# A change to a kernel

A Trainium2 kernel in raw Bass. Each change is traced through the code before it is run; then its result is given, and at the end why.

## The inputs

From the reference program:

~~~python
D_MODEL = 1024
BATCH = 1
SEQ = 512
DEPTH = 2
NORM_EPS = 1e-6
D_FF = 2816
D_MIX = D_MODEL
MLA_HEADS = 8
MLA_NOPE_DIM = 64
MLA_ROPE_DIM = 32
MLA_V_DIM = 64
MLA_QK_DIM = MLA_NOPE_DIM + MLA_ROPE_DIM
MLA_Q_RANK = 256
MLA_KV_RANK = 128
MLA_WIDTH = MLA_HEADS * MLA_V_DIM
ROPE_THETA = 10000.0
Q_BLOCK = 128
CONV_WIDTH = D_MIX // 4
CONV_KERNEL = 31
HY_WIDTH = D_MIX - MLA_WIDTH - CONV_WIDTH
HY_ORDER = 2
HY_SHORT_KERNEL = 3
HY_EMB_DIM = 33
HY_FILTER_DIM = 64
HY_FAST_DECAY_PCT = 0.3
HY_SLOW_DECAY_PCT = 1.5
HY_DECAY_TARGET = 1e-2
HY_FILTER_OUT = HY_ORDER * 2 * HY_WIDTH
IN_MLA_Q = MLA_Q_RANK
IN_MLA_KV = MLA_KV_RANK
IN_MLA_KPE = MLA_ROPE_DIM
IN_CONV = 2 * CONV_WIDTH
IN_HY = (HY_ORDER + 1) * HY_WIDTH
OFF_Q = 0
OFF_KV = OFF_Q + IN_MLA_Q
OFF_KPE = OFF_KV + IN_MLA_KV
OFF_CONV = OFF_KPE + IN_MLA_KPE
OFF_HY = OFF_CONV + IN_CONV
IN_COLS = OFF_HY + IN_HY
DEPTH_2 = 1
MEM_LEN = 256
HEAD_DIM = 64
NSA_HEADS = 16
NSA_KV_GROUPS = 4
CMP_LEN = 32
CMP_STRIDE = 16
def setup_inputs(seed=0):
    out = dict(first_inputs(seed))
    for name, value in second_inputs(seed + 1).items():
        if name != "x":
            out[name + "_2"] = value
    return out
def setup_inputs(seed=0):
    import zlib
    import numpy as np
    out = dict(_drawn_inputs(seed))
    spreads = {}
    factors = {'conv_ln_b': 2.895,
     'hy_filt_freq': 5.54,
     'g_mix_2': 3.128,
     'cmp_pos_k_2': 64.0,
     'cmp_pos_v_2': 64.0,
     'b_rg_a_2': 33.855,
     'b_rg_i_2': 8.0,
     'g_mem_2': 8.0,
     'g_mlp_2': 10.204,
     'g_final_2': 8.065,
     'conv_b_2': 3.632}
    for name, (base, spread) in spreads.items():
        noise = np.random.default_rng([zlib.crc32(name.encode()), seed]).standard_normal(out[name].shape)
        drawn = base * np.exp(spread * noise) if base else spread * noise
        out[name] = __import__('jax').numpy.asarray(drawn.astype(out[name].dtype))
    for name, factor in factors.items():
        out[name] = (out[name] * factor).astype(out[name].dtype)
    return out
~~~

## The kernel

This version passes the check below. Parts that the changes do not touch are left out, as marked.

~~~python
import itertools
import math
from contextlib import ExitStack
import numpy as np
import concourse.bass as bass
from concourse import mybir
F32 = mybir.dt.float32
F32R = mybir.dt.float32r
I32 = mybir.dt.int32
ALU = mybir.AluOpType
ACT = mybir.ActivationFunctionType
AX = mybir.AxisListType
P = 128
T = 512
TB = T // P
D = 1024
KC = D // P
F = 2816
PARTS = (12, 10)
DEPTH = 2
# ... lines 21 to 31 left out
HD = 64
NCMP = (T - 32) // 16 + 1
CPAD = 32
# ... lines 35 to 56 left out
def column_places():
    at, places = 0, {}
    for layer in range(DEPTH):
# ... lines 60 to 63 left out
        places[name] = at
        at += n
    return places, at
def stream():
# ... lines 68 to 72 left out
    def ffn(parts, per):
        for part in parts:
            add(8, per * part)
            add(part, 8)
# ... lines 77 to 100 left out
    before = FIRST[s - 1] if s else 0
# ... lines 102 to 104 left out
class Walk:
# ... lines 106 to 108 left out
    def gemm(self):
        self.n += 1
        self.m += 1
        return self.n - 1, self.m - 1
# ... lines 113 to 116 left out
    def bank(self):
        self.m += 1
        return self.m - 1
def at_turn(base, per, i):
    return base if i is None else i * per + base
def build(nc, d):
    places, ncols = column_places()
    plan, _ = stream()
    ctx = ExitStack()
    with ctx:
# ... lines 127 to 129 left out
        K1 = 1024
        KB2 = T * 4
        X_AT, U_AT, RING_AT = 0, 16 * K1, 48 * K1
        H_AT = 96 * K1
        TMP_AT = 144 * K1
        ROPE_AT = 166 * K1
        SMALL_AT = 170 * K1
        x = place("x", [P, KC, T], F32, X_AT)
        u_hi = place("u_hi", [P, KC, T], F32R, U_AT)
        u_lo = place("u_lo", [P, KC, T], F32R, U_AT + 16 * K1)
# ... lines 140 to 144 left out
        sq = [place(f"sq{i}", [P, T], F32, TMP_AT + i * KB2) for i in range(2)]
        std = place("std", [P, T], F32, TMP_AT + 2 * KB2)
        rinv = place("rinv", [P, T], F32, TMP_AT + 3 * KB2)
        full = [place(f"full{i}", [P, T], F32, TMP_AT + (4 + i) * KB2) for i in range(3)]
# ... lines 149 to 152 left out
        cols = place("cols", [P, ncols], F32, SMALL_AT)
        at = SMALL_AT + (ncols * 4 + 31) // 32 * 32
        ident = place("ident", [P, P], F32, at)
        ones = place("ones", [P, P], F32, at + 512)
        rot = place("rot", [P, P], F32, at + 1024)
        mx, nb, sums, e0, ri = (place(name, [P, 8, 8], F32, at + 1536 + 256 * k)
# ... lines 159 to 163 left out
        R_AT = 175 * K1
        def mid(name, shape, at, dt=F32):
            return place(name, shape, dt, at)
# ... lines 167 to 207 left out
        w_qn = mid("w_qn", [P, 2, HEADS * NOPE], R_AT + 8 * K1)
        w_qr = mid("w_qr", [P, 2, HEADS * ROPE], R_AT + 12 * K1)
        w_kvb = mid("w_kvb", [P, 2, T], TMP_AT + 7 * KB2)
        w_extra = [[mid(f"w_extra_{part}{j}", [P, KC * P], R_AT + (16 + 8 * j + 4 * e) * K1, F32R)
                    for e, part in enumerate(("hi", "lo"))] for j in range(2)]
        pt = [mid(f"pt{i}", [P, 1, TB, P], R_AT + 2 * i * K1) for i in range(4)]
        y2 = mid("y2", [P, KC, T], R_AT)
        gm0 = mid("gm0", [P, 2, T], R_AT + 16 * K1)
        w_ra = mid("w_ra", [P, 2, KC, P], H_AT)
        xc = [mid(f"xc{i}", [P, T], H_AT + (8 + 2 * i) * K1) for i in range(2)]
        kx = mid("kx", [P, 2, MEM], H_AT + 12 * K1)
# ... lines 219 to 225 stand in the diff
        mem_lo = mid("mem_lo", [P, KC, MEM], H_AT + 37 * K1, F32R)
        qx = mid("qx", [P, 2, T], R_AT + 16 * K1)
        ox = mid("ox", [P, 2, T], R_AT + 28 * K1)
        w_xo = mid("w_xo", [P, 2, D], R_AT + 20 * K1)
        gm2 = sg[1]
        prob_x = [mid(f"prob_x{i}", [P, MEM], TMP_AT + 4 * KB2 + i * MEM * 4) for i in range(6)]
        ptx = [mid(f"ptx{i}", [P, 4, P], H_AT + (40 + 2 * i) * K1) for i in range(2)]
        q2 = mid("q2", [P, KC, T], H_AT)
        k2 = mid("k2", [P, 2, GROUPS, T], H_AT + 16 * K1)
        v2 = mid("v2", [P, 2, TB, 2, P], H_AT + 32 * K1)
        w_c1 = place("w_c1", [P, 8, SLOT], F32, RING_AT)[:, :, KC * P:SLOT].rearrange("p s (c n) -> p s c n", n=256)
        c_dup = mid("c_dup", [P, GROUPS, T], H_AT + 4 * K1)
# ... lines 238 to 254 left out
        ring = banks[0:4]
# ... lines 256 to 271 left out
        taken = [sem(f"taken{i}") for i in range(4)]
        sq_ready = sem("sq_ready")
        sq_used = sem("sq_used")
        sum_done = sem("sum_done")
        rinv_ready = sem("rinv_ready")
        gate_ready = sem("gate_ready")
        hid_full = sem("hid_full")
        u_full = sem("u_full")
# ... lines 280 to 284 left out
        vec_ready = sem("vec_ready")
        act_ready = sem("act_ready")
# ... lines 287 to 346 left out
        def col(name, layer, k, rows=P):
            c = places[(name, layer) if layer is not None else name] + k
            return cols[0:rows, c:c + 1]
# ... lines 350 to 353 left out
        def wait_taken(eng, m, i=None):
            eng.wait_ge(taken[m % 4], at_turn(m // 4 + 1, 1, i))
# ... lines 356 to 401 left out
        TURN, VALUES = 3, 4
# ... lines 403 to 432 left out
        def _(pool):
            n = layer = 0
            for k, first, count in plan:
                def split(j, i=None, dst=None, back=SPLIT):
# ... lines 437 to 440 left out
                    if i is not None:
                        pool.sem_inc(pool_tick, 1)
                    if i is not None or m >= SPLIT:
                        pool.wait_ge(gemm_done, at_turn(m - back + 1, RING, i))
                        if i is not None:
                            pool.sem_inc(pool_tick, 1)
# ... lines 447 to 449 left out
                    for q in range(PIECES):
                        part = slice(q * size, q * size + size)
                        ins = pool.tensor_tensor(lo[:, part], raw[:, part], hi[:, part].bitcast(F32), ALU.subtract)
                    ins.then_inc(w_split, 1)
                if (k, count) == (8, 8) and layer < DEPTH:
                    for j in range(2):
                        split(j)
                    pool.wait_ge(vec_ready, 3 + 15 * layer + 6)
# ... lines 458 to 473 left out
        def _(pe):
            w = Walk()
            def open_bank(m, i=None):
                if i is not None or m >= 4:
                    pe.wait_ge(taken[m % 4], at_turn(m // 4, 1, i))
                return ring[m % 4]
# ... lines 480 to 495 left out
            def norm(tiles, size=T, split=True, m=None):
                m = w.bank() if m is None else m
                out = open_bank(m)
                for c in range(tiles):
                    pe.wait_ge(sq_ready, w.sq + 1)
                    pe.matmul(out[:, 0:size], ones[:, :], sq[w.sq % 2][:, 0:size], start=(c == 0),
                              stop=(c == tiles - 1)).then_inc(sq_used, 1)
                    w.sq += 1
                w.full += tiles
                w.norm += 1
                if split:
                    w.split += tiles
            def norm_x(split=True):
                m = w.bank()
                w.sq += KC
                w.full += KC
                w.norm += 1
                if split:
                    w.split += KC
                square_sums(m)
            def square_sums(m):
# ... lines 517 to 522 stand in the diff
                    if j == 0 and behind_first is not None:
                        behind_first()
                with pe.Fori(1, count // 4) as i:
                    for j in range(4):
                        body(j, i)
                w.n += count
                w.m += count
            def ffn(parts, per, steps=None, layer=0):
                at = 0
                m_sums = w.bank()
                w.sq += KC
                w.full += KC
                w.norm += 1
                w.split += KC
                for p, part in enumerate(parts):
                    behind = (lambda: square_sums(m_sums)) if p == 0 else None
                    def up(j, i):
                        ready = u_arrives if i is None and j == 0 and p == 0 else None
                        multiply(w.n + j, open_bank(w.m + j, i)[:, :], KC, lambda c: u_hi[:, c, :],
                                 lambda c: u_lo[:, c, :], i, ready)
                    for count in steps[p] if steps else (per * part,):
                        looped(count, up, behind)
                        behind = None
                        if steps:
                            filter_products(layer, at)
                            at += 1
                    def down(j, i):
                        ready = (lambda c: pe.wait_ge(h_ready, w.hid + c + 1)) if i is None and j == 0 else None
                        multiply(w.n + j, open_bank(w.m + j, i)[:, :], part, lambda c: h_hi[:, c, :],
                                 lambda c: h_lo[:, c, :], i, ready)
                    looped(8, down)
                    w.hid += part
                    if steps and p == 0:
                        filter_products(layer, at)
                        at += 1
# ... lines 558 to 589 left out
            def attention(units, beside_slot):
                u0, p0 = w.unit, w.part
                for m in range(w.m - 4, w.m):
                    wait_taken(pe, m)
                for s in range(len(units) + VALUES):
# ... lines 595 to 614 left out
                    if s >= VALUES and (s - VALUES) % 2 == 1:
                        both = [(units[s - VALUES - 1 + e], u0 + s - VALUES - 1 + e) for e in range(2)]
# ... lines 617 to 635 left out
            def pairs(units):
                u0, p0 = w.unit, w.part
                steps = len(units) // 2
# ... lines 639 to 647 left out
                for s in range(steps + 2):
# ... lines 649 to 672 left out
                    def project(gap, gaps):
                        nonlocal at
                        end = FIRST[s] + CHUNKS[s] * (gap + 1) // gaps if s < steps else at
                        for g in range(at, end):
# ... lines 677 to 682 left out
                            bank = beside[b % 2]
# ... lines 684 to 762 left out
            def mixer(layer):
# ... lines 764 to 829 left out
                outs = [open_bank(m) for a, m in at["back", 0]]
# ... lines 831 to 877 left out
                def beside_slot(s):
# ... lines 879 to 885 left out
                    elif s == 7:
                        pe.wait_ge(act_ready, w.act + 6)
                    elif s == 12:
                        pe.wait_ge(vec_ready, v0 + 8)
                        sums_of_squares(banks[3])
                    elif s == 15:
                        pe.wait_ge(vec_ready, v0 + 11)
# ... lines 893 to 898 left out
                    elif s == 26:
                        pe.wait_ge(vec_ready, v0 + 13)
# ... lines 901 to 908 left out
                pe.wait_ge(vec_ready, v0 + 7)
# ... lines 910 to 949 left out
            pe.wait_ge(consts_in, 16 * 3)
            pe.wait_ge(vec_ready, 1)
            w.vec += 1
            w.loads += 2
            for layer in range(DEPTH):
                ffn(PARTS, 2, STEPS1, layer)
                if layer == 0:
                    w.vec += 2
# ... lines 958 to 968 stand in the diff
                if t == 0:
                    pe.wait_ge(small_in, 16 * w.loads)
                wait_taken(pe, w.m - 3)
                for k in range(2):
                    a, m = w.small()
                    pe.matmul(open_bank(m)[:, :], w_ra[:, k, t, :], xc[t % 2][:, :], start=True,
                              stop=True).then_inc(aux_done, 1)
                if t == 4:
                    pe.wait_ge(mem_squared, 1)
                    a, m = w.small()
                    out = open_bank(m)
# ... lines 980 to 1004 left out
            def cross(k):
                if k < 8:
                    hp, i = divmod(k, TB)
                    if k == 0:
                        for m in range(kx_ready - 5, kx_ready + 1):
                            wait_taken(pe, m)
                        pe.wait_ge(vec_ready, w.vec)
# ... lines 1012 to 1122 left out
        def _(act):
            w = Walk()
            def done(n, i=None):
                act.wait_ge(gemm_done, at_turn(n + 1, 4, i))
            def take(dst, src, m, func=ACT.Copy, **kw):
                return act.activation(dst, src, func, **kw).then_inc(taken[m % 4], 1)
# ... lines 1129 to 1131 left out
            def to_high(dst):
                act.wait_ge(u_full, w.full + 1)
                act.activation(dst, full[w.split % 3][:, 0:dst.shape[-1]], ACT.Copy).then_inc(u_hi_ready, 1)
                w.full += 1
                w.split += 1
            def norm(srcs, dim, ready, highs=None, size=T, between=None, m=None):
                for c, s in enumerate(srcs):
                    ready(c)
                    if w.sq >= 2:
                        act.wait_ge(sq_used, w.sq - 1)
                    act.activation(sq[w.sq % 2][:, 0:size], s, ACT.Square).then_inc(sq_ready, 1)
                    w.sq += 1
                if between is not None:
                    between()
                m = w.bank() if m is None else m
                act.wait_ge(sq_used, w.sq)
                if w.norm:
                    act.wait_ge(rinv_ready, w.norm)
                take(std[:, 0:size], ring[m % 4][:, 0:size], m, ACT.Sqrt, scale=1.0 / dim, bias=col("eps", None, 0))
                w.norm += 1
                if highs is None:
                    w.full += len(srcs)
                else:
                    for dst in highs:
                        to_high(dst)
            def norm_x(ready, scaled_later=False, split=True, over_operands=False):
                for c in range(KC):
                    ready(c)
                    if w.sq >= 2:
                        act.wait_ge(sq_used, w.sq - 1)
                    act.activation(sq[w.sq % 2][:, :], x[:, c, :], ACT.Square).then_inc(sq_ready, 1)
                    w.sq += 1
                    if scaled_later and not over_operands:
                        to_high(u_hi[:, c, :])
                if over_operands:
                    for c in range(KC):
                        to_high(u_hi[:, c, :])
                m = w.bank()
                w.sums += 1
                act.wait_ge(sum_done, w.sums)
                if w.norm:
                    act.wait_ge(rinv_ready, w.norm)
                take(std[:, :], ring[m % 4][:, :], m, ACT.Sqrt, scale=1.0 / D, bias=col("eps", None, 0))
                w.norm += 1
                if not split:
                    w.full += KC
                elif not scaled_later:
                    for c in range(KC):
                        to_high(u_hi[:, c, :])
            def high_tiles(a=0, b=KC):
                return [u_hi[:, c, :] for c in range(a, b)]
            def x_updated(c):
                wait_taken(act, w.m - KC + c)
# ... lines 1185 to 1188 left out
            def ffn(parts, per, steps=None, layer=0):
                at = 0
                for p, part in enumerate(parts):
                    first = 0
                    def chunk(i, c):
                        if per == 2:
                            wait_taken(act, w.m + 2 * c, i)
                            act.activation(sg[c % 2][:, :], full[c % 2][:, :], ACT.Silu).then_inc(gate_ready, 1)
                        else:
                            m = w.m + c
                            done(w.n + c, i)
                            act.activation(sg[c % 2][:, :], ring[m % 4][:, :], ACT.Relu)\
                               .then_inc(act_ready, 1)
                        act.wait_ge(hid_full, at_turn(w.hid + c + 1, 4 // per, i))
                        act.sem_inc(act_tick, 1)
                        dst = h_hi[:, first + c, :] if i is None else \
                            h_hi[:, bass.ds(i * (4 // per) + first + c, 1), :].rearrange("p o t -> p (o t)")
                        act.activation(dst, htmp[c % 2][:, :], ACT.Copy).then_inc(h_hi_ready, 1)
                    def turn(i):
                        for c in range(4 // per):
                            chunk(i, c)
                    for count in steps[p] if steps else (per * part,):
                        looped(count, 4, turn)
                        w.n += count
                        w.m += count
                        w.hid += count // per
                        first += count // per
                        if steps:
                            filter_sines(layer, at)
                            at += 1
                    if per == 1:
                        w.act += part
                    w.n += 8
                    w.m += 8
                    if steps and p == 0:
                        filter_sines(layer, at)
                        at += 1
# ... lines 1226 to 1270 left out
            def attention(units, beside_slot):
                u0, p0 = w.unit, w.part
                for s in range(len(units) + TURN):
# ... lines 1274 to 1284 left out
                    if s < len(units):
# ... lines 1286 to 1291 left out
                        act.activation(keep[:, 0:n], sc[:, 0, 0:n], ACT.Exp, bias=nb[:, j, 0:1],
                                       scale=u["scale"], accum_out=sums[:, j, 0:1]).then_inc(exp_done, 1)
# ... lines 1294 to 1297 left out
            def pairs(units):
                u0, p0, i0 = w.unit, w.part, w.item
                steps = len(units) // 2
                marks, m_out = {}, None
                turns = turns_before = 0
                for s in range(steps + 2):
# ... lines 1304 to 1333 left out
                    for e in range(2):
# ... lines 1335 to 1343 left out
                        if s < steps:
# ... lines 1345 to 1351 left out
                            for b in range(2):
                                act.activation(keep[b][:, 0:n_], sc[:, b, 0:n_], ACT.Exp, bias=nb[:, j, b:b + 1],
                                               scale=u["scale"], accum_out=sums[:, j, b:b + 1])\
# ... lines 1355 to 1361 left out
            def mixer(layer):
# ... lines 1363 to 1378 left out
                def square(src):
# ... lines 1380 to 1435 left out
                def deviation(src, used, dim):
                    act.wait_ge(sq_used, used)
                    act.wait_ge(rinv_ready, w.norm)
                    act.activation(std[:, :], src, ACT.Sqrt, scale=1.0 / dim, bias=col("eps", None, 0)).then_inc(root_in, 1)
                    w.norm += 1
                def high(c, src, full_at):
                    act.wait_ge(u_full, full_at)
                    act.activation(u_hi[:, c, :], src, ACT.Copy).then_inc(u_hi_ready, 1)
# ... lines 1444 to 1447 left out
                def beside_slot(s):
                    if s < 6:
                        h = s + 2
                        act.wait_ge(rope_put, 3 * layer + 3)
                        act.activation(q_all[NOPE:QK, h, :], htmp[h // 4][ROPE * (h % 4):ROPE * (h % 4) + ROPE, :],
                                       ACT.Copy).then_inc(act_ready, 1)
                    elif s in (8, 10):
                        act.wait_ge(vec_ready, v0 + 8 + (s - 8) // 2)
# ... lines 1456 to 1458 left out
                    elif s in (17, 18):
                        act.wait_ge(vec_ready, v0 + 12 + s - 17)
# ... lines 1461 to 1468 left out
                    elif s in (27, 28):
                        act.wait_ge(vec_ready, v0 + 14 + s - 27)
                        act.activation(y_conv[:, s - 27, :], y_conv[:, s - 27, :], ACT.Silu,
                                       bias=col("ln_b", layer, s - 27)).then_inc(act_ready, 1)
                    elif s == 29:
                        for t in range(2):
                            act.wait_ge(act_ready, w.act + 7 + t)
# ... lines 1476 to 1496 left out
            load_filter(0)
            act.wait_ge(consts_in, 16 * 3)
            w.vec += 1
            for layer in range(DEPTH):
                if layer:
                    load_filter(layer)
                norm_x((lambda c: None) if layer == 0 else x_updated, scaled_later=True)
                ffn(PARTS, 2, STEPS1, layer)
# ... lines 1505 to 1520 stand in the diff
                w.gemm()
                n, m = w.gemm()
                done(n)
                if t >= 2:
                    act.wait_ge(vec_ready, v0 + t - 1)
                take(gg[t % 2][:, :], ring[m % 4][:, :], m, ACT.Gelu_apprx_tanh)
                n, m = w.gemm()
                done(n)
                if t >= 1:
                    act.wait_ge(vec_ready, v0 + t)
                take(gm1[:, :], ring[m % 4][:, :], m, ACT.Sigmoid)
                for k, (dst, b) in enumerate(((rs, "b_a"), (isg, "b_i"))):
# ... lines 1533 to 1538 left out
                act.activation(th[:, :], rs[:, :], ACT.Tanh, scale=lamt[:, 7, t:t + 1]).then_inc(act_ready, 1)
                act.wait_ge(act_ready, w.act + 1)
                act.activation(sqt[:, :], th[:, :], ACT.Sqrt).then_inc(act_ready, 1)
# ... lines 1542 to 1549 left out
                elif t == 3:
                    act.wait_ge(mem_in, 16)
                    act.activation(mem_sq[:, :, :], mem_t[:, :, :], ACT.Square).then_inc(mem_squared, 1)
# ... lines 1553 to 1560 left out
            act.wait_ge(vec_ready, w.vec)
# ... lines 1562 to 1576 left out
            def cross(k):
# ... lines 1578 to 1584 left out
                if k < 8:
                    for e in range(2):
# ... lines 1587 to 1590 left out
                        act.activation(prob_x[x_ % 6][:, :], score_x[e][:, 0:MEM], ACT.Exp, bias=nb[:, x_ % 8, 0:1],
                                       scale=HD ** -0.5, accum_out=sums[:, x_ % 8, 0:1]).then_inc(x_exp, 1)
            for side in range(2):
                if side == 1:
                    act.wait_ge(vec_ready, w.vec)
# ... lines 1596 to 1630 left out
                else:
                    small_load(w_xo[:, :, :], d["w_xo"])
                    for e in range(2):
                        dst = v_cmp[CPAD * e:CPAD * e + NCMP, :, e, :]
# ... lines 1635 to 1674 left out
        def _(dve):
            w = Walk()
            links = [0]
            def step(ins):
                links[0] += 1
                ins.then_inc(dve_link, 1)
                return links[0]
            def link(ins):
                dve.wait_ge(dve_link, step(ins))
            def done(n, i=None):
                dve.wait_ge(gemm_done, at_turn(n + 1, 4, i))
# ... lines 1686 to 1690 left out
            def norm(srcs, gains, outs=None, lows=None, highs=None, size=T, signal=None, gathered=False, m=None,
                     root=None):
                if root is None:
                    m = w.bank() if m is None else m
                    if not gathered:
                        w.sq += len(srcs)
                    wait_taken(dve, m)
                else:
                    dve.wait_ge(root_in, root)
                if w.full:
                    dve.wait_ge(u_full, w.full)
                if w.hid:
                    dve.wait_ge(hid_full, w.hid)
                dve.reciprocal(rinv[:, 0:size], std[:, 0:size]).then_inc(rinv_ready, 1)
                w.norm += 1
                dve.wait_ge(rinv_ready, w.norm)
                count = len(srcs)
                for c in range(count + 1):
                    if c < count:
                        if outs is not None:
                            out = outs[c]
                        else:
                            out = full[(w.split + c) % 3][:, 0:size]
                            if w.split + c >= 3:
                                dve.wait_ge(u_ready, w.split + c - 2)
                        dve.scalar_tensor_tensor(out, srcs[c], gains(c), rinv[:, 0:size], ALU.mult,
                                                 ALU.mult).then_inc(signal or u_full, 1)
                    if c >= 1 and outs is None:
                        dve.wait_ge(u_hi_ready, w.split + c)
                        dve.tensor_tensor(lows[c - 1], full[(w.split + c - 1) % 3][:, 0:size],
                                          highs[c - 1].bitcast(F32), ALU.subtract).then_inc(u_ready, 1)
                w.full += count
                if outs is None:
                    w.split += count
            def x_tiles():
                return [x[:, c, :] for c in range(KC)]
            def norm_x(name, layer, gathered=True):
                norm(x_tiles(), lambda c: col(name, layer, c), lows=[u_lo[:, c, :] for c in range(KC)],
                     highs=[u_hi[:, c, :] for c in range(KC)], gathered=gathered)
            def pass_over_x(scale, gains=None, over_operands=False):
                def scaled(c):
# ... lines 1732 to 1735 left out
                    dve.tensor_scalar(full[(w.split + c) % 3][:, :], x[:, c, :], gains(c), None,
                                      ALU.mult).then_inc(u_full, 1)
                def low(c):
                    dve.wait_ge(u_hi_ready, w.split + c + 1)
                    dve.tensor_tensor(u_lo[:, c, :], full[(w.split + c) % 3][:, :],
                                      u_hi[:, c, :].bitcast(F32), ALU.subtract).then_inc(u_ready, 1)
                at_once = gains is not None and not over_operands
                for c in range(KC + 1):
                    if c < KC:
                        tile = x[:, c, :]
                        if scale is not None:
                            n, m = w.gemm()
                            done(n)
                            dve.scalar_tensor_tensor(tile, ring[m % 4][:, :], scale, tile, ALU.mult,
                                                     ALU.add).then_inc(taken[m % 4], 1)
# ... lines 1751 to 1753 left out
                    if c:
                        dve.wait_ge(sq_ready, w.sq + 1)
                        square = sq[w.sq % 2][:, :]
                        if c == 1:
                            dve.tensor_copy(std[:, :], square).then_inc(sq_used, 1)
                        else:
                            dve.wait_ge(sq_used, w.sq)
                            dve.tensor_tensor(std[:, :], std[:, :], square, ALU.add).then_inc(sq_used, 1)
# ... lines 1762 to 1770 left out
                if gains is not None:
                    w.full += KC
                    w.split += KC
                    m = w.bank()
                    wait_taken(dve, m)
                    dve.wait_ge(u_full, w.full)
                    if w.hid:
                        dve.wait_ge(hid_full, w.hid)
# ... lines 1779 to 1784 stand in the diff
                    body(i)
            def add_to_x(scale):
                def turn(i):
                    for j in range(4):
                        m = w.m + j
                        tile = x[:, j, :] if i is None else \
                            x[:, bass.ds(i * 4 + j, 1), :].rearrange("p o t -> p (o t)")
                        done(w.n + j, i)
                        dve.scalar_tensor_tensor(tile, ring[m % 4][:, :], scale, tile, ALU.mult,
                                                 ALU.add).then_inc(taken[m % 4], 1)
# ... lines 1795 to 1801 stand in the diff
                    def chunk(i, c):
                        turn_size = 4 // per
                        hid = htmp[c % 2][:, :]
                        if per == 2:
                            gate, up = w.m + 2 * c, w.m + 2 * c + 1
                            done(w.n + 2 * c, i)
                            dve.tensor_tensor(full[c % 2][:, :], ring[gate % 4][:, :], rinv[:, :],
                                              ALU.mult).then_inc(taken[gate % 4], 1)
                            done(w.n + 2 * c + 1, i)
                            dve.tensor_tensor(hid, ring[up % 4][:, :], rinv[:, :],
                                              ALU.mult).then_inc(taken[up % 4], 1)
# ... lines 1813 to 1815 left out
                        else:
                            m = w.m + c
                            dve.wait_ge(act_ready, at_turn(w.act + c + 1, 4, i))
                            dve.tensor_tensor(full[c % 2][:, :], sg[c % 2][:, :], rinv[:, :],
                                              ALU.mult).then_inc(taken[m % 4], 1)
# ... lines 1821 to 1823 left out
                        dst = h_lo[:, first + c, :] if i is None else \
# ... lines 1825 to 1833 left out
                    for count in steps[p] if steps else (per * part,):
# ... lines 1835 to 1837 left out
                        w.hid += count // per
                        first += count // per
                        if per == 2:
                            w.gate += count // per
                        if steps:
                            filter_angles(layer, at)
                            at += 1
                    if per == 1:
                        w.act += part
                    scale = 0.5 if per == 2 else 1.0
                    if p < len(parts) - 1:
                        add_to_x(scale)
# ... lines 1850 to 1855 stand in the diff
                link(dve.tensor_scalar(n, a, 1.0 / (2.0 * math.pi), MAGIC, ALU.mult, ALU.add))
                link(dve.tensor_scalar(n, n, MAGIC, None, ALU.subtract))
                for part in TWO_PI:
                    link(dve.scalar_tensor_tensor(a, n, -part, a, ALU.mult, ALU.add))
            def clamp_angle(a):
                return dve.tensor_scalar(a, a, 3.1415925, -3.1415925, ALU.min, ALU.max)
            def filter_angles(layer, at):
                if at == 0 and layer == 0:
# ... lines 1864 to 1869 left out
                    dve.wait_ge(vec_ready, w.vec)
# ... lines 1871 to 1873 left out
                elif 1 <= at < 4:
# ... lines 1875 to 1878 left out
                    elif layer == 0:
                        dve.wait_ge(act_ready, w.act)
# ... lines 1881 to 1910 left out
            def rotate(raw, outs, cos, sin, rows, cols_, m_raw, temps=sq, mark=None):
# ... lines 1912 to 1919 left out
                dve.tensor_tensor(t2, ring[m % 4][0:rows, 0:cols_], sin, ALU.mult)\
                   .then_inc(taken[m % 4], 1)
                dve.wait_ge(dve_link, links[0])
                wait_taken(dve, m)
                for k, (out, r0) in enumerate(outs):
# ... lines 1925 to 1928 left out
                    ins = dve.tensor_tensor(out, a_, b_, ALU.add)
# ... lines 1930 to 1932 left out
            def attention(units, take_tile, beside_slot):
                u0, p0, i0 = w.unit, w.part, w.item
# ... lines 1935 to 1941 left out
                        dve.tensor_scalar(nb[:, j, 0:1], mx[:, j, 0:1], -u["scale"], None, ALU.mult)\
# ... lines 1943 to 1960 left out
            def pairs(units, take_tile):
                u0, p0, i0 = w.unit, w.part, w.item
                steps = len(units) // 2
# ... lines 1964 to 1993 left out
                        dve.scalar_tensor_tensor(nb[:, j, 0:2], mx[:, j, 0:2], -u["scale"],
                                                 floors[:, 2 * u["i"]:2 * u["i"] + 2], ALU.mult, ALU.min)\
# ... lines 1996 to 2042 left out
            def mixer(layer):
# ... lines 2044 to 2057 left out
                def convolve(count):
                    for t, tap in itertools.islice(taps, count):
# ... lines 2060 to 2063 left out
                        else:
                            ins = dve.scalar_tensor_tensor(acc, src, c("conv_w", TAPS * t + tap), acc,
# ... lines 2066 to 2106 left out
                def gated(o, ch):
# ... lines 2108 to 2118 left out
                    ins = dve.scalar_tensor_tensor(tmp, parity(hy[:, k, :]), weighed[:, k:k + 1],
# ... lines 2120 to 2127 left out
                def rope(i, raw, cos, sin, turned_, mark=None):
# ... lines 2129 to 2133 left out
                    ins = dve.tensor_tensor(t2, turned_, sin, ALU.mult)
# ... lines 2135 to 2191 left out
                def inverted(i, quarter):
                    part = slice(P * quarter, P * quarter + P)
                    if quarter == 0:
                        dve.wait_ge(root_in, 4 * layer + i)
                        dve.wait_ge(u_full, w.full)
                        dve.wait_ge(vec_ready, w.vec)
                    ins = dve.reciprocal(rinv[:, part], std[:, part])
                    if quarter == 3:
                        ins.then_inc(rinv_ready, 1)
# ... lines 2201 to 2206 left out
                def beside_slot(s):
# ... lines 2208 to 2220 left out
                    elif s in (19, 20):
                        dve.wait_ge(rinv_ready, w.norm)
                        scaled(hy[:, s - 15, :], c("g_out", s - 13)).then_inc(u_full, 1)
# ... lines 2224 to 2226 left out
                    elif s in (26, 27):
                        dve.wait_ge(rinv_ready, w.norm)
# ... lines 2229 to 2237 left out
                dve.wait_ge(rinv_ready, w.norm)
                dve.wait_ge(act_ready, w.act)
                for t in range(2):
                    scaled(y_conv[:, t, :], c("g_out", 4 + t)).then_inc(u_full, 1)
                w.full += 2
                for t in range(2):
                    low(4 + t, y_conv[:, t, :])
                norm([y_mla[:, k, :] for k in range(4)], lambda k: c("g_out", k),
                     lows=[u_lo[:, k, :] for k in range(4)], highs=[u_hi[:, k, :] for k in range(4)],
                     root=4 * layer + 4)
                pass_over_x(1.0, lambda k: col("g_ffn2", layer, k), over_operands=True)
            arrived(dve.memset(ones[:, :], 1.0))
            dve.wait_ge(consts_in, 16 * 3)
            w.loads += 2
            pass_over_x(None, lambda k: col("g_ffn1", 0, k))
# ... lines 2253 to 2280 stand in the diff
            def causal_conv(t):
                m = mark(t)
                dve.wait_ge(gemm_done, n0 + 3 * t + 1)
                src, acc = ring[m % 4], xc[t % 2]
                link(dve.tensor_scalar(acc[:, :], src[:, :], col("conv_w2", None, 4 * t + 3),
                                       col("conv_b2", None, t), ALU.mult, ALU.add))
                for k in (2, 1):
                    link(dve.scalar_tensor_tensor(acc[:, 3 - k:T], src[:, 0:T - 3 + k], col("conv_w2", None, 4 * t + k),
                                                  acc[:, 3 - k:T], ALU.mult, ALU.add))
                dve.scalar_tensor_tensor(acc[:, 3:T], src[:, 0:T - 3], col("conv_w2", None, 4 * t),
                                         acc[:, 3:T], ALU.mult, ALU.add).then_inc(taken[m % 4], 1)
            causal_conv(0)
            for t in range(KC):
# ... lines 2294 to 2300 left out
                dve.wait_ge(act_ready, w.act + 2)
# ... lines 2302 to 2312 left out
                if t == 4:
                    wait_taken(dve, mark(4) + 5)
                    link(dve.reciprocal(rinv[:, 0:MEM], std[:, 0:MEM]))
                if t in (4, 5):
                    for c in range(4 * (t - 4), 4 * (t - 4) + 4):
                        ins = dve.scalar_tensor_tensor(mem_t[:, c, :], mem_t[:, c, :], col("g_mem", None, c),
                                                       rinv[:, 0:MEM], ALU.mult, ALU.mult)
                    if t == 5:
                        ins.then_inc(mem_scaled, 1)
                if t == 6:
                    dve.wait_ge(mem_high, 1)
                    for c in (0, 4):
# ... lines 2325 to 2330 stand in the diff
            dve.wait_ge(small_in, 16 * w.loads)
            done(w.n - 1)
            step(dve.memset(k_cmp[:, :, :, :], 0.0))
            step(dve.memset(v_cmp[:, :, :, :], 0.0))
            step(dve.memset(floors[:, 0:8:2], 1e30))
            link(dve.tensor_scalar(floors[:, 1:8:2], cols[:, places["padfloor"]:places["padfloor"] + TB], -HD ** -0.5,
                                   None, ALU.mult))
            flat = GROUPS * NCMP
            def cross(k):
# ... lines 2340 to 2361 left out
            for side in range(2):
# ... lines 2363 to 2374 left out
                for k in range(2):
                    outs = [(k2[HD * half:HD * half + HD, side, 2 * k + par, :], HD * par)
# ... lines 2377 to 2468 left out
def layout(a):
    k = shape_constants()
    w = {8: [], 10: [], 12: []}
    def ffn(i, name):
        gate, up, down = (a[f"{name}_w_{x}"][i] for x in ("gate", "up", "down"))
        first = 0
        for part in PARTS:
            c = slice(P * first, P * (first + part))
            pair = np.stack([_blocks(gate[:, c], KC), _blocks(up[:, c], KC)], 1)
            w[8].append(pair.reshape(2 * part, P, D))
            w[part].append(_blocks(down[c], part))
            first += part
# ... lines 2481 to 2510 left out
    cols = []
# ... lines 2512 to 2564 left out
~~~

## The check

Each version is built for the chip and then run in the instruction-level simulator with its race detector on. The run must end, and the outputs must be finite and agree with the reference within bounds. A version can fail by a data race, a semaphore race, a deadlock, NaN or inf, wrong values, a read of memory that it has not written, or a refusal by the build. The simulator fills memory that was never written with NaN and refuses most reads of bytes that still belong to an earlier tile. The race detector takes semaphore waits and drains, with what follows from them, as order. Queue order serves between TensorE's matmuls and transposes, except in the row-tile case below; on another engine it does not order a compute instruction's write after an earlier compute instruction's read, whatever the distance. It also counts as data races, when nothing orders them, two engines on one PSUM bank and 32-partition quadrant, reads included; two matmuls from different row tiles of one tiling mode into one bank and quadrant; and two Pool instructions in which different Q7 cores both read or both write the same 16 partitions, the cores being counted from each operand's start partition. A wait on an engine's compute instruction covers its earlier compute instructions. Most reads of SBUF or PSUM bytes last written under another tensor's name are refused, padding included.

## Change 1, to the kernel above

~~~diff
--- before.py
+++ after.py
@@ -219,7 +219,8 @@
         vx = mid("vx", [P, 2, MEM], H_AT + 14 * K1)
         rs, sqt, gm1, rw, ra, rh = (mid(name, [P, T], H_AT + (16 + 2 * i) * K1)
                                     for i, name in enumerate(("rs", "sqt", "gm1", "rw", "ra", "rh")))
-        lamt = mid("lamt", [P, 8, KC], H_AT + 28 * K1)
+        both = mid("both", [P, T], R_AT + 28 * K1)
+        lamt = mid("lamt", [P, 10, KC], R_AT + 30 * K1)
         mem_t = mid("mem_t", [P, KC, MEM], R_AT + 20 * K1)
         mem_sq = mid("mem_sq", [P, KC, MEM], H_AT + 29 * K1)
         mem_hi = mid("mem_hi", [P, KC, MEM], H_AT + 29 * K1, F32R)
@@ -517,6 +518,19 @@
                 out = open_bank(m)
                 pe.wait_ge(sq_used, w.sq)
                 pe.matmul(out[:, :], ones[:, :], std[:, :], start=True, stop=True).then_inc(sum_done, 1)
+            def norm_twice():
+                both_m, first_m = w.bank(), w.bank()
+                q0 = w.sq
+                w.sq += 2 * KC
+                w.full += KC
+                w.norm += 2
+                w.split += KC
+                for e, (m, sums_) in enumerate(((both_m, std), (first_m, both))):
+                    out = open_bank(m)
+                    pe.wait_ge(sq_used, q0 + 2 * KC - 3 + e)
+                    pe.matmul(out[:, :], ones[:, :], sums_[:, :], start=True, stop=False)
+                    pe.wait_ge(sq_ready, q0 + 2 * KC - 1 + e)
+                    pe.matmul(out[:, :], ones[:, :], sq[(q0 + e) % 2][:, :], start=False, stop=True).then_inc(sq_used, 1)
             def looped(count, body, behind_first=None):
                 for j in range(4):
                     body(j, None)
@@ -958,11 +972,10 @@
                     w.act += 2
                 mixer(layer)
                 ffn(PARTS, 2)
-            norm_x(split=False)
-            norm(KC)
+            norm_twice()
             w.loads += 1
             w.vec += 1
-            w.act += 2
+            w.act += 5
             for t in range(KC):
                 for k in range(3):
                     of_u(u_arrives if t == 0 and k == 0 else None)
@@ -1505,16 +1518,34 @@
                 mixer(layer)
                 norm_x(x_updated, scaled_later=True, over_operands=True)
                 ffn(PARTS, 2)
-            norm_x(x_updated, split=False)
-            u0 = w.full
-            norm([x[:, c, :] for c in range(KC)], D, lambda c: act.wait_ge(u_full, u0 - KC + c + 1), high_tiles())
+            gain = cols[:, places["g_final1"]:places["g_final1"] + KC]
+            act.activation(lamt[:, 0, :], cols[:, places["lam"]:places["lam"] + KC], ACT.Abs)\
+               .then_inc(act_ready, 1)
+            act.activation(lamt[:, 6, :], gain, ACT.Square).then_inc(act_ready, 1)
+            act.activation(lamt[:, 9, 0:1], col("eps", None, 0), ACT.Square).then_inc(act_ready, 1)
+            act.wait_ge(act_ready, w.act + 3)
+            act.activation(lamt[:, 1, :], lamt[:, 0, :], ACT.Exp, scale=-1.0).then_inc(act_ready, 1)
+            act.activation(lamt[:, 6, :], lamt[:, 6, :], ACT.Sqrt, bias=col("eps", None, 0)).then_inc(act_ready, 1)
+            w.act += 5
+            act.wait_ge(act_ready, w.act)
+            for c in range(KC):
+                x_updated(c)
+                for e in range(2):
+                    act.wait_ge(sq_used, w.sq - 1)
+                    act.activation(sq[w.sq % 2][:, :], x[:, c, :], ACT.Square,
+                                   scale=1.0 if e else lamt[:, 6, c:c + 1]).then_inc(sq_ready, 1)
+                    w.sq += 1
+            for e, (root, bias) in enumerate(((std, lamt[:, 9, 0:1]), (both, col("eps", None, 0)))):
+                m = w.bank()
+                act.wait_ge(sq_used, w.sq - 1 + e)
+                if e == 0:
+                    act.wait_ge(rinv_ready, w.norm)
+                take(root[:, :], ring[m % 4][:, :], m, ACT.Sqrt, scale=1.0 / D, bias=bias)
+            w.norm += 2
+            for dst in high_tiles():
+                to_high(dst)
             small_load(w_ra[:, :, :, :], d["w_ra"])
             act.dma_start(mem_t[:, :, :], d["mem_t"]).then_inc(mem_in, 16)
-            act.activation(lamt[:, 0, :], cols[:, places["lam"]:places["lam"] + KC], ACT.Abs)\
-               .then_inc(act_ready, 1)
-            act.wait_ge(act_ready, w.act + 1)
-            act.activation(lamt[:, 1, :], lamt[:, 0, :], ACT.Exp, scale=-1.0).then_inc(act_ready, 1)
-            w.act += 2
             w.vec += 1
             v0 = w.vec
             for t in range(KC):
@@ -1779,6 +1810,48 @@
                     dve.reciprocal(rinv[:, :], std[:, :]).then_inc(rinv_ready, 1)
                     w.norm += 1
                     dve.wait_ge(rinv_ready, w.norm)
+            def lambda_rate():
+                w.act += 5
+                dve.wait_ge(act_ready, w.act)
+                lam = cols[:, places["lam"]:places["lam"] + KC]
+                e, s, t_, z, p = (lamt[:, k, :] for k in (1, 2, 3, 4, 5))
+                link(dve.tensor_scalar(t_, e, 2.0, None, ALU.add))
+                link(dve.reciprocal(t_, t_))
+                link(dve.tensor_tensor(s, e, t_, ALU.mult))
+                link(dve.tensor_tensor(z, s, s, ALU.mult))
+                link(dve.tensor_scalar(p, z, 1.0 / 17, 1.0 / 15, ALU.mult, ALU.add))
+                for k in (13, 11, 9, 7, 5, 3, 1):
+                    link(dve.tensor_tensor(p, p, z, ALU.mult))
+                    link(dve.tensor_scalar(p, p, 1.0 / k, None, ALU.add))
+                link(dve.tensor_tensor(p, p, s, ALU.mult))
+                link(dve.tensor_scalar(t_, lam, -1.0, 0.0, ALU.mult, ALU.max))
+                link(dve.scalar_tensor_tensor(t_, p, 2.0, t_, ALU.mult, ALU.add))
+                link(dve.tensor_scalar(lamt[:, 7, :], t_, 4.0, None, ALU.mult))
+                link(dve.tensor_tensor(lamt[:, 8, :], cols[:, places["g_final1"]:places["g_final1"] + KC],
+                                       cols[:, places["g_mix2"]:places["g_mix2"] + KC], ALU.mult))
+                w.vec += 1
+                dve.sem_inc(vec_ready, 1)
+            def pass_over_both(scale):
+                for c in range(KC + 1):
+                    if c < KC:
+                        n, m = w.gemm()
+                        done(n)
+                        dve.scalar_tensor_tensor(x[:, c, :], ring[m % 4][:, :], scale, x[:, c, :], ALU.mult,
+                                                 ALU.add).then_inc(taken[m % 4], 1)
+                        wait_taken(dve, m)
+                    if 1 <= c < KC:
+                        for sums_ in (std, both):
+                            dve.wait_ge(sq_ready, w.sq + 1)
+                            square = sq[w.sq % 2][:, :]
+                            if c == 1:
+                                dve.tensor_copy(sums_[:, :], square).then_inc(sq_used, 1)
+                            else:
+                                dve.wait_ge(sq_used, w.sq - 1)
+                                dve.tensor_tensor(sums_[:, :], sums_[:, :], square, ALU.add).then_inc(sq_used, 1)
+                            w.sq += 1
+                    if c == 1:
+                        lambda_rate()
+                w.sq += 2
             def looped(turns, body):
                 body(None)
                 with dve.Fori(1, turns) as i:
@@ -1795,7 +1868,7 @@
                 looped(2, turn)
                 w.n += 8
                 w.m += 8
-            def ffn(parts, per, gains=None, steps=None, layer=0):
+            def ffn(parts, per, gains=None, steps=None, layer=0, both_norms=False):
                 at = 0
                 for p, part in enumerate(parts):
                     first = 0
@@ -1850,6 +1923,8 @@
                         if steps:
                             filter_angles(layer, at)
                             at += 1
+                    elif both_norms:
+                        pass_over_both(scale)
                     else:
                         pass_over_x(scale, gains)
             def reduce_angle(a, n):
@@ -2253,28 +2328,12 @@
             for layer in range(DEPTH):
                 ffn(PARTS, 2, None, STEPS1, layer)
                 mixer(layer)
-                ffn(PARTS, 2, (lambda k: col("g_ffn1", layer + 1, k)) if layer < DEPTH - 1 else None)
-            norm(x_tiles(), lambda c: col("g_final1", None, c), outs=x_tiles(), gathered=True)
-            norm_x("g_mix2", None, gathered=False)
+                ffn(PARTS, 2, (lambda k: col("g_ffn1", layer + 1, k)) if layer < DEPTH - 1 else None,
+                    both_norms=layer == DEPTH - 1)
+            norm(x_tiles(), lows=[u_lo[:, c, :] for c in range(KC)],
+                 highs=[u_hi[:, c, :] for c in range(KC)], gains=lambda c: lamt[:, 8, c:c + 1], gathered=True)
+            first_m = w.bank()
             w.loads += 1
-            w.act += 2
-            dve.wait_ge(act_ready, w.act)
-            lam = cols[:, places["lam"]:places["lam"] + KC]
-            e, s, t_, z, p = (lamt[:, k, :] for k in (1, 2, 3, 4, 5))
-            link(dve.tensor_scalar(t_, e, 2.0, None, ALU.add))
-            link(dve.reciprocal(t_, t_))
-            link(dve.tensor_tensor(s, e, t_, ALU.mult))
-            link(dve.tensor_tensor(z, s, s, ALU.mult))
-            link(dve.tensor_scalar(p, z, 1.0 / 17, 1.0 / 15, ALU.mult, ALU.add))
-            for k in (13, 11, 9, 7, 5, 3, 1):
-                link(dve.tensor_tensor(p, p, z, ALU.mult))
-                link(dve.tensor_scalar(p, p, 1.0 / k, None, ALU.add))
-            link(dve.tensor_tensor(p, p, s, ALU.mult))
-            link(dve.tensor_scalar(t_, lam, -1.0, 0.0, ALU.mult, ALU.max))
-            link(dve.scalar_tensor_tensor(t_, p, 2.0, t_, ALU.mult, ALU.add))
-            link(dve.tensor_scalar(lamt[:, 7, :], t_, 4.0, None, ALU.mult))
-            w.vec += 1
-            dve.sem_inc(vec_ready, 1)
             n0, m0, v0 = w.n, w.m, w.vec
             def mark(t):
                 return m0 + 5 * t + (1 if t > 4 else 0)
@@ -2325,6 +2384,13 @@
                         dve.tensor_tensor(mem_lo[:, c:c + 4, :], mem_t[:, c:c + 4, :],
                                           mem_hi[:, c:c + 4, :].bitcast(F32), ALU.subtract).then_inc(mem_low, 1)
             w.n, w.m, w.aux = n0 + 3 * KC, m0 + 5 * KC + 1, w.aux + 2 * KC + 1
+            wait_taken(dve, first_m)
+            dve.reciprocal(both[:, :], both[:, :]).then_inc(rinv_ready, 1)
+            w.norm += 1
+            dve.wait_ge(rinv_ready, w.norm)
+            for c in range(KC):
+                step(dve.scalar_tensor_tensor(x[:, c, :], x[:, c, :], col("g_final1", None, c), both[:, :], ALU.mult,
+                                              ALU.mult))
             w.loads += 8
             w.n += 6
             w.m += 6
~~~

### Trace

1. Hunks in order.
- Placement: new `both` [P,T] at R_AT+28K; `lamt` grows to [P,10,KC] and moves to R_AT+30K.
- PE `norm_twice`: two banks, operands `std`, `both`, `sq`; semaphores `sq_used`, `sq_ready`, no `sum_done`.
- PE main: replaces `norm_x(split=False)` and `norm(KC)`; `w.act += 5`.
- ACT main: five `lamt` activations moved early, 16 squares, two Sqrt takes, eight `to_high`.
- DVE `lambda_rate`, `pass_over_both`: sums into `std` and `both`, `lamt[:,2..8]`, `vec_ready`.
- DVE `ffn` flag `both_norms`.
- DVE main: one `norm` with gains `lamt[:,8]`; `first_m`.
- DVE after the t-loop: reciprocal of `both`, scaling of `x`.

2. Space and aliasing. R_AT = 175K, so `both` is 203K..205K and `lamt` 205K..205K+320 B. `w_extra` already reaches R_AT+32K, so the total does not grow. `both` overlaps `ox` (R_AT+28K..32K) and `w_extra[1][1]` (R_AT+28K..32K); `lamt` lies in the second half of the same range. `mem_t` ends at R_AT+28K and touches neither.

3. Is the first `lamt` write ordered after PE reads of `w_extra[1][1]` in the mixer? The Abs now comes with no wait of its own, directly after ACT's `ffn(PARTS, 2)`. There ACT waited `wait_taken` on banks of the last ffn, which DVE released after `done`, a wait on `gemm_done`. That covers PE's earlier matmuls. The pool's write of the lo half precedes those PE reads through `w_split`. Whether `w_extra` is also used during the last ffn is in lines left out. `both` is first written by DVE at c = 1 after `done(n)`, with the same cover.

4. Is the `ox` write ordered after the last uses of `both` and `lamt`? DVE reads `both` in `step(...)`. Next, `link(dve.tensor_scalar(floors...))` waits on `dve_link` up to `links[0]`, which includes those eight steps. ACT's last read of `lamt[:,7]` is the Tanh, followed by `act.wait_ge(act_ready, w.act + 1)`, and DVE waits `act_ready, w.act + 2`. The writer of `ox` is left out; on DVE it would follow the link.

5. `lamt` on ACT, with a = w.act. Abs, Square and Square give a+1..a+3. `act.wait_ge(act_ready, w.act + 3)` precedes Exp and the in-place Sqrt of slot 6, which give a+4 and a+5. `act.wait_ge(act_ready, w.act)` at a+5 precedes the use of slot 6 as scale and slot 9 as bias. Only `lamt[:, 9, 0:1]` is written and only that is read. All three engines add 5. The Abs, Square and Sqrt functions, pointer scale and pointer bias are all SBUF fp32 operands on ScalarE and legal. The `cols` names `g_final1`, `g_mix2` and `lam` exist, since the old code used `col(name, None, c)`.

6. Square pipeline, with q0 = w.sq on entry. Square k (k = 2c+e, 0..15) goes to `sq[(q0+k)%2]` and makes `sq_ready` = q0+k+1. Before it ACT waits `sq_used ≥ q0+k-1`. DVE consumes k = 0..13 (c = 1..7, two each), and consumer k raises `sq_used` to q0+k+1. For k = 2 the wait is q0+1, the consumer of k = 0, which read the same slot. For k = 15 it is q0+14, the consumer of k = 13. Even k, the scaled squares, go to `std`; odd k go to `both`. DVE then does `w.sq += 2`, so all three engines end at q0+16.

7. Can ACT's wait be met by a different increment? DVE consumers k and k+1 increment in the order of one queue, and k+1 adds no value below q0+k+1. DVE's own wait `sq_used ≥ w.sq - 1` at consumer k is q0+k-1, the consumer k-2, which last wrote the same sum. At k = 2 that is the copy into `std`. The read-after-write is closed.

8. The copy into `std` at c = 1 against the earlier DVE reciprocal of `std`: that was followed by `dve.wait_ge(rinv_ready, w.norm)`. The earlier PE read of `std` in `square_sums` precedes the gemm that `done(n)` waits on.

9. PE. For e = 0 it waits `sq_used ≥ q0+13` (consumer 12, the last add to `std`), then `sq_ready ≥ q0+15` (k = 14, slot q0%2, scaled). For e = 1 it waits q0+14 (consumer 13, the last add to `both`), then q0+16 (k = 15, slot (q0+1)%2). PE's increments should be q0+15 and q0+16.

10. Is PE's first increment ordered after DVE's q0+14? PE's e = 0 wait on `sq_used` is only q0+13. It also waits on `sq_ready ≥ q0+15`, from square k = 14, whose ACT wait was q0+13 as well. `open_bank(both_m)` waits for the take of bank both_m-4, the down gemm c = 4, which is earlier still. So the accumulating matmul of e = 0, `.then_inc(sq_used, 1)`, depends on consumer 12 and square 14 only. Consumer 13, `dve.tensor_tensor(sums_[:, :], sums_[:, :], square, ALU.add).then_inc(sq_used, 1)` on `both`, is unordered with it. The value q0+14 can come from either engine.

11. Who waits for q0+14? ACT before square k = 15, which overwrites the slot that consumer 13 reads, and PE at e = 1, before reading `both`. For the PE wait, its own e = 0 increment lifts q0+13 to q0+14 with no DVE involvement. Square 14 also needs `x_updated(7)`. DVE issued that update at c = 7 before consumers 12 and 13, so it adds no order. In timing, consumer 13 starts right after 12. PE needs square 14, which starts after consumer 12, plus an fp32 matmul of 512 columns, so DVE most likely increments first. The wait still remains one that two different increments can meet: nothing in PE's waits covers consumer 13. In the old code PE incremented `sq_used` only in `norm`, where it was the sole consumer, and `square_sums` used `sum_done`.

12. Takes. For e = 0 ACT waits `sq_used ≥ q0+15`. This can be consumer 13 plus PE e = 0; PE e = 1 follows PE e = 0 on the same engine, so e = 0 is always included and the bank and `std` reads are complete. For e = 1, q0+16 needs all of them. Each group opens with `start=True` in its own bank, both_m%4 and first_m%4, which differ.

13. `rinv_ready`. ACT and PE add 2 to w.norm. DVE adds 1 in `norm` and 1 after the t-loop. Does ACT wait for the late one early? The `std` write at t = 4 sits in lines left out. The printed wait at e = 0 uses the value before the addition, so no deadlock shows. `w.full` and `w.split` rise by 8 on all engines, and each takes two banks.

14. Late scaling of `x`. ACT's square reads are covered by the take of first_m (`wait_taken(dve, first_m)`). DVE's reads of `x` in `norm` are followed by waits on `u_hi_ready`, which cover `u_full`. The in-place reciprocal is followed by its `rinv_ready` wait.

15. Values. With r1² = mean(x²)+eps, mean(y²)+eps = mean((g²+eps)x²)/r1² + eps²/r1². That equals `std`²/r1², so u = x·g·g2/`std` matches the two norms. The scale sqrt(g²+eps) and the bias eps² agree.

16. Weighing. Counts, banks, aliasing and algebra close as far as printed. The one fault is in steps 10 and 11: PE's e = 0 increment and DVE's consumer-13 increment on `sq_used` are unordered, and both can satisfy the waits for q0+14. The unordered reads of `both` and the overwrite of `sq` follow from that ambiguity, so it ranks first. The forecast is a semaphore race, with a data race on `both` or `sq` as the alternative report.

Verdict before the run: it fails with a semaphore race (chance of passing: 20 in 100).

### Result

The version failed with a semaphore race.

~~~text
SemaphoreRace: PE (I-12116) increments semaphore 113:sq_used from 88 to 89 and is not ordered after Activation (I-19112)'s wait for it >= 88, which can be met by DVE (I-23407) (incremented it to 88) and also by this update: on hardware the wait may pass after either.
~~~

## Trying a fix

Step 10 found this fault, and step 11 the wait that it spoils. With q0 = 74, Activation's wait for 88 stands before square 15, DVE's consumer 13 makes 88, and PE's e = 0 matmul makes 89 after waiting only for 87. That matmul must wait for 88.

~~~diff
--- before.py
+++ after.py
@@ -528,5 +528,5 @@
                 for e, (m, sums_) in enumerate(((both_m, std), (first_m, both))):
                     out = open_bank(m)
-                    pe.wait_ge(sq_used, q0 + 2 * KC - 3 + e)
+                    pe.wait_ge(sq_used, q0 + 2 * KC - 2)
                     pe.matmul(out[:, :], ones[:, :], sums_[:, :], start=True, stop=False)
                     pe.wait_ge(sq_ready, q0 + 2 * KC - 1 + e)
~~~

Values up to q0+14 then come from DVE alone, and both PE increments follow the one that Activation's wait counts. The same wait covers the last add to `both`. No deadlock arises, since consumer 13 needs only square 13, and no count or address moves. The remaining risk is a hidden second fault: `rinv_ready` now lags by one during the t-loop, whose write of `std` is partly left out. Chance of passing: 82 in 100.

The patched version passed the check.

The run confirms that waiting for q0+14 before PE's first increment cures the race; the patched version was not run on a chip. It gives up an overlap: the e = 0 `start=True` matmul needs only q0+13, so the new wait could stand before the incrementing matmul instead. "must wait for 88" is too strong: signalling `sum_done` is another place to mend. Consumer 13 needs more than "only square 13": it also stands in DVE's queue behind the wait for the last down gemm, which PE issues before `norm_twice`, so still no deadlock arises. Its wait for `sq_used` at q0+12 adds nothing, because square 13 had waited for the same value.

## Why change 1 failed

The race detector's rule decides: an increment that a wait for at least a count did not count is safe when ordered after that wait, or after the increments it counted. In the printed old lines PE raised `sq_used` only in `norm`, as sole consumer, while `square_sums` signalled on `sum_done`. The Trainium skill page "Trainium Architecture — The Big Picture" says engines synchronize only through semaphores, so an early PE increment could let ACT overwrite a slot DVE still reads.

The trace in hindsight. Steps 10 and 11 decided it, and both hold: they found PE's e = 0 increment unordered with DVE's q0+14 and named ACT's wait before square 15. Step 7 looked at DVE's increments only and missed PE's for that wait, which step 10 made good. Step 11's remark that the old PE code raised `sq_used` only in `norm` holds for the printed lines only, since the body of `sums_of_squares` is left out. Step 1 is loose twice: only the Abs and the Exp on `lamt` were moved, the other three activations being new, and DVE does not write slot 6 of its range `lamt[:,2..8]`, which is ACT's. Step 5 gave a wrong ground for `lam`, which the old code reached through `places["lam"]` and not through `col`. Steps 3, 4 and 13 rested on left-out lines (`w_extra` use, the writer of `ox`, the later `std` write); the patched version keeps those placements and waits unchanged and passed, so in the simulator they hold no fault. The second exposure in step 11, PE's read of `both` behind a wait that its own increment could meet, is closed as well, because PE now waits for q0+14 before its first increment. Step 11's estimate that DVE increments first was not tested on a chip.

To carry over. When a change makes a second engine increment a counting semaphore, list each wait that the new increment could help to meet but that is not meant to count it, and check that the new increment is ordered behind that wait or behind the increments it counts; otherwise add a wait before the new increment or give it its own semaphore.
